# Per-phase gather pacing, and the per-tile final normalisation split into a deferred "last" and "store" step

A Trainium2 kernel in raw Bass, reviewed for correctness before it was run.

## The reference

~~~python
import jax, jax.numpy as jnp
from jax import lax
import numpy as np
D_MODEL = 1024
BATCH = 1
SEQ = 512
DEPTH = 1
EPS = 1e-6
N_MEM = 256
BRANCH_WIDTH = 512
N_BRANCH = 3
HG_HEADS = 4
HG_DK = 128
HG_DV = 128
HG_WIDTH = HG_HEADS * HG_DV
HG_CHUNK = 64
SC_WIDTH = BRANCH_WIDTH
SC_KERNEL = 3
MX_HEADS = 4
MX_HD = 128
MX_WIDTH = MX_HEADS * MX_HD
IN_SPLITS = tuple(BRANCH_WIDTH * i for i in range(1, 10))
IN_COLS = 9 * BRANCH_WIDTH + N_BRANCH * D_MODEL
PEER_HEADS = 8
PEER_NKEYS = 128
PEER_N = PEER_NKEYS * PEER_NKEYS
PEER_DQ = 256
PEER_TOPK = 16
PEER_TOKEN_BLOCK = 128
kernel_name = "hybrid_hgrn2_shortconv_memattn_peer_encoder"
def rms_norm(x, g):
    xf = x.astype(jnp.float32)
    y = xf * lax.rsqrt(jnp.mean(xf * xf, axis=-1, keepdims=True) + EPS)
    return (y * g.astype(jnp.float32)).astype(x.dtype)
def hgrn2_chunk_scan(q, k, v, log_f):
    B, S, H, _ = q.shape
    C = HG_CHUNK
    n = S // C
    to_chunks = lambda t: t.reshape(B, n, C, H, t.shape[-1]).transpose(0, 3, 1, 2, 4)
    q, k, v, log_f = map(to_chunks, (q, k, v, log_f))
    G = jnp.cumsum(log_f, axis=3)
    G_ref = G[:, :, :, C // 2 - 1:C // 2, :]
    q_r = q * jnp.exp(G - G_ref)
    k_r = k * jnp.exp(G_ref - G)
    scores = jnp.einsum('bhncd,bhnsd->bhncs', q_r, k_r)
    mask = jnp.tril(jnp.ones((C, C), dtype=bool))
    intra = jnp.einsum('bhncs,bhnse->bhnce', jnp.where(mask, scores, 0.0), v)
    G_last = G[:, :, :, -1:, :]
    dS = jnp.einsum('bhncd,bhnce->bhnde', k * jnp.exp(G_last - G), v)
    decay = jnp.exp(G_last[:, :, :, 0, :])
    def step(S_prev, inp):
        dS_c, dec_c = inp
        return dec_c[..., None] * S_prev + dS_c, S_prev
    S0 = jnp.zeros((B, H, q.shape[-1], v.shape[-1]), jnp.float32)
    _, S_start = lax.scan(step, S0, (jnp.moveaxis(dS, 2, 0), jnp.moveaxis(decay, 2, 0)))
    S_start = jnp.moveaxis(S_start, 0, 2)
    inter = jnp.einsum('bhncd,bhnde->bhnce', q * jnp.exp(G), S_start)
    o = intra + inter
    return o.transpose(0, 2, 3, 1, 4).reshape(B, S, H, v.shape[-1])
def hgrn2_direction(q, v, z, lb, reverse):
    B, S = z.shape[:2]
    zf = z.astype(jnp.float32)
    log_f = jnp.log(lb + (1.0 - lb) * jax.nn.sigmoid(zf))
    k = (1.0 - lb) * jax.nn.sigmoid(-zf)
    heads = lambda t: t.reshape(B, S, HG_HEADS, HG_DK)
    args = (heads(q), heads(k), v.reshape(B, S, HG_HEADS, HG_DV), heads(log_f))
    if reverse:
        args = tuple(jnp.flip(t, axis=1) for t in args)
    o = hgrn2_chunk_scan(*args)
    return jnp.flip(o, axis=1) if reverse else o
def token_mixers(h, mem, w_in, lb, hg_norm_g, sc_conv_w, mem_norm_g, w_mem_kv, w_branch, w_out):
    B, S, _ = h.shape
    proj = h @ w_in
    hq, hi, hf_fwd, hf_bwd, hg, sb, sc, sh, mq, gates = jnp.split(proj, IN_SPLITS, axis=-1)
    q = jax.nn.silu(hq.astype(jnp.float32))
    v = hi.astype(jnp.float32)
    o = hgrn2_direction(q, v, hf_fwd, lb[0], False) + hgrn2_direction(q, v, hf_bwd, lb[1], True)
    o = o * lax.rsqrt(jnp.mean(o * o, axis=-1, keepdims=True) + EPS)
    y_hg = (o.reshape(B, S, HG_WIDTH) * hg_norm_g.astype(jnp.float32)
            * jax.nn.silu(hg.astype(jnp.float32))).astype(h.dtype)
    u = sc * sh
    conv = lax.conv_general_dilated(u, sc_conv_w[:, None, :], window_strides=(1,), padding='SAME',
                                    dimension_numbers=('NWC', 'WIO', 'NWC'),
                                    feature_group_count=SC_WIDTH)
    y_sc = sb * conv
    m = rms_norm(mem, mem_norm_g)
    mk, mv = jnp.split(m @ w_mem_kv, 2, axis=-1)
    qh = mq.reshape(B, S, MX_HEADS, MX_HD)
    kh = mk.reshape(B, N_MEM, MX_HEADS, MX_HD)
    vh = mv.reshape(B, N_MEM, MX_HEADS, MX_HD)
    logits = jnp.einsum('bshd,bmhd->bhsm', qh, kh).astype(jnp.float32) * (MX_HD ** -0.5)
    p = jax.nn.softmax(logits, axis=-1).astype(h.dtype)
    y_mx = jnp.einsum('bhsm,bmhd->bshd', p, vh).reshape(B, S, MX_WIDTH)
    branches = jnp.stack([y_hg, y_sc, y_mx], axis=2)
    projected = jnp.einsum('bsnc,ncd->bsnd', branches, w_branch)
    gate = jax.nn.sigmoid(gates.reshape(B, S, N_BRANCH, D_MODEL))
    merged = jnp.sum(gate * projected, axis=2)
    return merged @ w_out
def peer(h, w_q, sub_keys, u, v):
    B, S, D = h.shape
    T = B * S
    hf = h.reshape(T, D)
    q = (hf @ w_q).reshape(T, PEER_HEADS, 2, PEER_DQ // 2).astype(jnp.float32)
    s = jnp.einsum('thpd,hpkd->thpk', q, sub_keys.astype(jnp.float32))
    top_s, top_i = lax.top_k(s, PEER_TOPK)
    cand_s = (top_s[:, :, 0, :, None] + top_s[:, :, 1, None, :]).reshape(T, PEER_HEADS, -1)
    cand_i = (top_i[:, :, 0, :, None] * PEER_NKEYS + top_i[:, :, 1, None, :]).reshape(T, PEER_HEADS, -1)
    best_s, best_pos = lax.top_k(cand_s, PEER_TOPK)
    expert_idx = jnp.take_along_axis(cand_i, best_pos, axis=-1)
    gate = jax.nn.softmax(best_s, axis=-1).astype(h.dtype)
    nb = T // PEER_TOKEN_BLOCK
    def block(args):
        xb, idxb, gb = args
        ub = jnp.take(u, idxb, axis=0)
        act = jax.nn.gelu(jnp.einsum('td,thkd->thk', xb, ub), approximate=False)
        vb = jnp.take(v, idxb, axis=0)
        return jnp.einsum('thk,thkd->td', gb * act, vb)
    out = lax.map(block, (hf.reshape(nb, PEER_TOKEN_BLOCK, D),
                          expert_idx.reshape(nb, PEER_TOKEN_BLOCK, PEER_HEADS, PEER_TOPK),
                          gate.reshape(nb, PEER_TOKEN_BLOCK, PEER_HEADS, PEER_TOPK)))
    return out.reshape(B, S, D)
def setup_inputs(seed: int = 0) -> dict:
    key = jax.random.key(seed)
    ks = jax.random.split(key, 20)
    f32 = jnp.float32
    nrm = lambda k, shape, scale: jax.random.normal(k, shape, f32) * scale
    gain = lambda k, shape: 1.0 + 0.05 * jax.random.normal(k, shape, f32)
    return {
        "x": nrm(ks[0], (BATCH, SEQ, D_MODEL), 1.0),
        "mem": nrm(ks[1], (BATCH, N_MEM, D_MODEL), 1.0),
        "norm_mix_g": gain(ks[2], (DEPTH, D_MODEL)),
        "w_in": nrm(ks[3], (DEPTH, D_MODEL, IN_COLS), D_MODEL ** -0.5),
        "hg_lb": nrm(ks[4], (DEPTH + 1, 2, HG_WIDTH), 0.1),
        "hg_norm_g": gain(ks[5], (DEPTH, HG_WIDTH)),
        "sc_conv_w": nrm(ks[6], (DEPTH, SC_KERNEL, SC_WIDTH), SC_KERNEL ** -0.5),
        "mem_norm_g": gain(ks[7], (DEPTH, D_MODEL)),
        "w_mem_kv": nrm(ks[8], (DEPTH, D_MODEL, 2 * MX_WIDTH), D_MODEL ** -0.5),
        "w_branch": nrm(ks[9], (DEPTH, N_BRANCH, BRANCH_WIDTH, D_MODEL), BRANCH_WIDTH ** -0.5),
        "w_out": nrm(ks[10], (DEPTH, D_MODEL, D_MODEL), D_MODEL ** -0.5),
        "norm_ffn_g": gain(ks[11], (DEPTH, D_MODEL)),
        "peer_w_q": nrm(ks[12], (DEPTH, D_MODEL, PEER_HEADS * PEER_DQ), D_MODEL ** -0.5),
        "peer_sub_keys": nrm(ks[13], (DEPTH, PEER_HEADS, 2, PEER_NKEYS, PEER_DQ // 2), (PEER_DQ // 2) ** -0.5),
        "peer_u": nrm(ks[14], (DEPTH, PEER_N, D_MODEL), D_MODEL ** -0.5),
        "peer_v": nrm(ks[15], (DEPTH, PEER_N, D_MODEL), D_MODEL ** -0.5),
        "final_norm_g": gain(ks[16], (D_MODEL,)),
    }
def reference(x, mem, norm_mix_g, w_in, hg_lb, hg_norm_g, sc_conv_w, mem_norm_g, w_mem_kv,
              w_branch, w_out, norm_ffn_g, peer_w_q, peer_sub_keys, peer_u, peer_v, final_norm_g):
    lb_table = jnp.cumsum(jax.nn.softmax(hg_lb.astype(jnp.float32), axis=0), axis=0)
    for l in range(DEPTH):
        h = rms_norm(x, norm_mix_g[l])
        x = x + token_mixers(h, mem, w_in[l], lb_table[l], hg_norm_g[l], sc_conv_w[l],
                             mem_norm_g[l], w_mem_kv[l], w_branch[l], w_out[l])
        h = rms_norm(x, norm_ffn_g[l])
        x = x + peer(h, peer_w_q[l], peer_sub_keys[l], peer_u[l], peer_v[l])
    return rms_norm(x, final_norm_g)
_drawn_inputs = setup_inputs
def setup_inputs(seed=0):
    import zlib
    import numpy as np
    out = dict(_drawn_inputs(seed))
    spreads = {}
    factors = {'hg_lb': 8.0,
     'hg_norm_g': 4.009,
     'mem_norm_g': 8.0,
     'norm_ffn_g': 8.0,
     'peer_w_q': 4.457,
     'peer_sub_keys': 4.439,
     'peer_u': 4.87,
     'peer_v': 4.419}
    for name, (base, spread) in spreads.items():
        noise = np.random.default_rng([zlib.crc32(name.encode()), seed]).standard_normal(out[name].shape)
        drawn = base * np.exp(spread * noise) if base else spread * noise
        out[name] = __import__('jax').numpy.asarray(drawn.astype(out[name].dtype))
    for name, factor in factors.items():
        out[name] = (out[name] * factor).astype(out[name].dtype)
    return out
~~~

## The kernel before

This version passed the check below.

Parts that the change does not touch are left out, as marked.

~~~python
from contextlib import ExitStack
import numpy as np
import concourse.bass as bass
from concourse import mybir
F32 = mybir.dt.float32
U32 = mybir.dt.uint32
BF16 = mybir.dt.bfloat16
ALU = mybir.AluOpType
ACT = mybir.ActivationFunctionType
AX_X = mybir.AxisListType.X
P = 128
T = 512
D = 1024
KD = D // P
NT = T // P
HALF = 256
TPH = HALF // P
HALVES = T // HALF
NMEM = 256
H = 4
CH = 64
NCH = T // CH
BW = 512
BC = BW // P
EPS = 1e-6
NEG = -3.0e38
HP = 16
PH = 8
NK = 128
TOP = 16
SLOTS = PH * TOP
RING = 6
GROUP = 2
QH = 8
HQ = PH // QH
SHARE = {"best": 2.5, "look": 2.5, "conv": 2.6, "mq": 2.6, "branch": 3.8, "logits": 2.0, "norm_att": 0.0, "values": 2.0, "hg": 3.0, "turn_p": 2.0, "hg_mul": 0.0,
         "wout": 2.6, "ffn": 2.0, "turn": 1.5, "query": 2.6, "keys": 1.0}
GROUP_SLOTS = 10
EARLY_END = 122
WSLOTS = 4
WCOLS = 256
CAND_ROWS = ((0, 1, 16), (1, 1, 8), (2, 1, 5), (3, 1, 4), (4, 4, 3), (8, 8, 1))
NCAND = sum(ni * nj for _, ni, nj in CAND_ROWS)
COL_Q, COL_V, COL_F, COL_B, COL_HG, COL_SB, COL_SC, COL_SH, COL_MQ, COL_GATE = (BW * i for i in range(10))
C_ID, C_ONE, C_IOTA = 0, 128, 256
C_N = C_IOTA + NCAND
S_MF, S_MB, S_KEEP = 0, 128, 256
S_N = S_KEEP + T
V_MIX, V_MEM, V_LB, V_HG, V_CONV = 0, 8, 16, 32, 36
V_N = 48
BRANCH_ORDER = (1, 2, 0)
def constants():
    c, m = np.zeros((P, C_N), np.float32), np.zeros((P, S_N), np.float32)
    c[:, C_ID:C_ID + P] = np.eye(P)
    c[:, C_ONE:C_ONE + P] = 1.0
    s, t = np.arange(P)[:, None], np.arange(P)[None, :]
    same = s // CH == t // CH
    m[:, S_MF:S_MF + P] = same & (s <= t)
    m[:, S_MB:S_MB + P] = same & (s >= t)
    m[:, S_KEEP:S_KEEP + T] = np.arange(T) % CH != 0
    c[:, C_IOTA:] = np.arange(NCAND)
    return c, m
def plan():
    steps = [("norm_mem",), ("square_in",), ("kv", 0), ("norm_in",), ("kv", 1), ("kv", 2), ("kv", 3)]
    steps += [("z", d, b) for d in range(2) for b in range(2)]
    steps += [("q", b) for b in range(2)] + [("v", b) for b in range(2)]
    def mixers(f):
        conv = [("conv", f, ch // 2, ch % 2, w) for ch in range(BC) for w in "ChB"]
        mq = [("mq", f, h // 2, h % 2) for h in range(H)]
        att = [("logits", f, 0)]
        for h in range(H):
            att += [("norm_att", f, h), ("hg", f, h // 2, h % 2), ("turn_p", f, h)]
            att += [("logits", f, h + 1)] if h + 1 < H else []
            att += [("hg_mul", f, h), ("values", f, h)]
        br = {n: [("branch", f, n, b, c) for b in range(4) for c in range(2)] for n in range(3)}
        return conv, mq, att, br
    def tail(f):
        return [("wout", f, b, t) for b in range(4) for t in range(TPH)] + [("ffn", f)], \
            [("turn", f, t) for t in range(TPH)]
    def scores(f, g):
        return [s for b in range(HQ * g, HQ * (g + 1)) for s in (("query", f, b, 0), ("query", f, b, 1), ("keys", f, b))]
    def topk(t, g):
        return [("best", t, g), ("look", t, g)]
    conv, mq, att, br = mixers(0)
    side = conv + mq + br[1]
    for s in [("logf",)] + [s for h in range(H) for s in (("elem", h, 0), ("elem", h, 1), *["side"] * 4, ("intra", h, 0),
                                                          "side", ("intra", h, 1), "side", ("o", h))]:
        if s != "side":
            steps.append(s)
        elif side:
            steps.append(side.pop(0))
    end, turns = tail(0)
    steps += side + att + br[2] + br[0] + end
    steps.append(("open", 0))
    steps += turns + scores(0, 0) + topk(0, 0)
    def mixed(main, other, every):
        out, other = [], list(other)
        for i, s in enumerate(main):
            out.append(s)
            if (i + 1) % every == 0 and other:
                out.append(other.pop(0))
        return out + other
    first = [[s for s in scores(0, g) + topk(0, g)] for g in range(1, QH)]
    conv, mq, att, br = mixers(1)
    end, turns = tail(1)
    early = mixed(conv + br[1], [s for g in range(QH) for s in topk(1, g)], 1)
    for h in range(H):
        att.insert(att.index(("logits", 1, 0)) if h == 0 else att.index(("norm_att", 1, h - 1)), mq[h])
    rest = att + br[2] + br[0] + end + turns + scores(1, 0) + topk(2, 0)
    more = [[s for s in scores(1, g) + topk(2, g)] for g in range(1, QH)]
    more.append([s for g in range(QH) for s in topk(3, g)])
    slot = 0
    pending = []
    def gather(n):
        nonlocal slot
        while n > 0:
            t, k = divmod(slot, SLOTS)
            m = min(n, SLOTS - k)
            steps.append(("gather", t, k, m))
            slot, n = slot + m, n - m
            steps.extend(pending)
            pending.clear()
            if k + m == SLOTS:
                steps.append(("drain", t))
                if t + 1 < NT:
                    steps.append(("open", t + 1))
                    pending.append(("last", t))
                else:
                    steps.append(("last", t))
    def spread(todo, until):
        start, done, whole = slot, 0.0, sum(SHARE[s[0]] for s in todo)
        for s in todo:
            done += SHARE[s[0]]
            n = round(done / whole * (until - start)) + start - slot
            gather(min(n - n % 2, 4))
            steps.append(s)
    for g in range(1, QH):
        spread(first[g - 1], GROUP_SLOTS * g)
    spread(early, EARLY_END)
    spread(rest, TPH * SLOTS - 4)
    gather(TPH * SLOTS - slot)
    for g in range(1, QH):
        spread(more[g - 1], TPH * SLOTS + GROUP_SLOTS * g)
    spread(more[-1], (TPH + 1) * SLOTS - 4)
    for t in range(NT):
        for g in range(QH):
            seen = sum(s[3] for s in steps[:steps.index(("look", t, g))] if s[0] == "gather")
            assert seen <= t * SLOTS + g * (SLOTS // QH), (t, g, seen)
    assert all(steps.index(("best", 1, g)) < steps.index(("mq", 1, 0, 0)) for g in range(QH))
    assert steps.index(("open", 1)) < steps.index(("wout", 1, 0, 0))
    while slot < NT * SLOTS:
        gather(SLOTS - slot % SLOTS)
    return steps
def tensor_order(steps):
    steps = [s for s in steps if s[0] not in ("best", "look")]
    i = 0
    while i < len(steps) - 1:
        a, b = steps[i:i + 2]
        if a[0] == "gather" and a[3] <= RING and (chunks_of(b) or b[0] in ("logits", "turn_p", "values")):
            steps[i:i + 2] = b, a
            i += 1
        i += 1
    return steps
def chunks_of(step):
    k = step[0]
    if k in ("norm_in", "norm_mem"):
        return [("B" if k == "norm_in" else "A", step)]
    if k == "kv":
        return [("A", (*step, c)) for c in range(2)]
    if k in ("z", "q"):
        return [("A", (*step, c)) for c in range(2)]
    if k == "v":
        return [("A", (*step, t)) for t in range(NT)]
    if k == "conv":
        return [("A" if step[4] == "C" else "B", step)]
    if k in ("mq", "query"):
        return [("A", step)]
    if k == "branch":
        return [("A", (*step, "gate")), ("B", (*step, "br"))]
    if k == "hg":
        return [("A", (*step, "z")), ("A", (*step, "ss"))]
    if k == "wout":
        return [("B", step)]
    if k in ("turn", "keys"):
        return [("A", (*step, g)) for g in range(2)]
    return []
def weights_of(step):
    k = step[0]
    if k == "kv":
        return [("kv", 0, D, WCOLS * step[1], WCOLS)]
    if k == "z":
        return [("in", 0, D, (COL_F, COL_B)[step[1]] + WCOLS * step[2], WCOLS)]
    if k == "q":
        return [("in", 0, D, COL_Q + WCOLS * step[1], WCOLS)]
    if k == "v":
        return [("in", 0, D, COL_V + WCOLS * step[1], WCOLS)]
    if k == "conv":
        return [("in", 0, D, {"C": COL_SC, "h": COL_SH, "B": COL_SB}[step[4]] + WCOLS * step[2], WCOLS)]
    if k == "mq":
        return [("in", 0, D, COL_MQ + WCOLS * step[2], WCOLS)]
    if k == "hg":
        return [("in", 0, D, COL_HG + WCOLS * step[2], WCOLS)]
    if k == "branch":
        _, _, n, b, _ = step
        return [("in", 0, D, COL_GATE + D * n + WCOLS * b, WCOLS), ("br", BW * n, BW, WCOLS * b, WCOLS)]
    if k == "wout":
        return [("out", 0, D, WCOLS * step[2], WCOLS)]
    if k == "query":
        return [("pq", 0, D, WCOLS * step[2], WCOLS)]
    return []
def build(nc, a, out):
    steps = plan()
    order = {"A": [], "B": []}
    blocks, block_of = [], {}
    block_end = []
    numbers = {}
    for s in steps:
        order_of_step = chunks_of(s)
        for r, key in order_of_step:
            order[r].append(key)
        for i, w in enumerate(weights_of(s)):
            half = s[1] if len(s) > 1 and s[0] not in ("kv", "z", "q", "v") else None
            b = numbers.setdefault((half, w), len(blocks))
            if b == len(blocks):
                blocks.append(w)
                block_end.append(None)
            block_of[s, i] = b
            block_end[b] = order_of_step[-1]
    place = {r: {key: i for i, key in enumerate(o)} for r, o in order.items()}
    with ExitStack() as ctx:
        def sb(name, shape, dt=F32):
            return ctx.enter_context(nc.sbuf_tensor(name, shape, dt))
        def sem(name):
            return ctx.enter_context(nc.semaphore(name))
        cst = sb("cst", [P, C_N])
        ident, ones = cst[:, C_ID:C_ID + P], cst[:, C_ONE:C_ONE + P]
        vec = sb("vec", [P, V_N])
        lbs = sb("lbs", [P, 3, 8])
        eps = sb("eps", [P, 1])
        keys = sb("keys", [P, HP * NK])
        g_ffn = sb("g_ffn", [P, D])
        g_fin = sb("g_fin", [P, D])
        hT = sb("hT", [P, KD, T])
        W = sb("W", [P, WSLOTS, KD * WCOLS])
        mkT = sb("mkT", [P, H, NMEM])
        mv = sb("mv", [P, NMEM // P, BW])
        oT = sb("oT", [P, H, T])
        ys = sb("ys", [P, 4096])
        y = [ys[:, n * BC * HALF:(n + 1) * BC * HALF].rearrange("p (c t) -> p c t", c=BC) for n in range(3)]
        score = ys[:, :].rearrange("p (t k) -> p t k", t=TPH)
        mx = sb("mx", [P, KD * HALF])
        merged = mx[:, :].rearrange("p (k t) -> p k t", k=KD)
        mqT = y[2]
        prob = ys[:, 3 * BC * HALF:3 * BC * HALF + 512].rearrange("p (t m) -> p t m", t=TPH)
        probT = ys[:, 3 * BC * HALF + 512:4096].rearrange("p (m t) -> p m t", m=2)
        WIN = HALF + 1
        csb = sb("csb", [P, 2, WIN])
        ub = sb("ub", [P, 2, HALF + 2])
        gsb = sb("gsb", [P, 2, HALF])
        tmp = sb("tmp", [P, 2, HALF])
        qpT = sb("qpT", [P, 2, HALF])
        tiny = sb("tiny", [P, 32])
        acts = sb("acts", [P, 3, RING])
        stage = sb("stage", [P, RING, 1], U32)
        diag = sb("diag", [P, RING, P])
        junk = qpT[:, :, :].rearrange("p c t -> p (c t)").bitcast(BF16)
        AR = RING * 2 * D + NT * D + TPH * D + 3 * HP * TOP + 2 * PH * NCAND + 3 * SLOTS + TOP * NCAND + 2 * NT * SLOTS
        arena = sb("arena", [P, AR])
        at = [0]
        def cut(n):
            at[0] += n
            assert at[0] <= AR, at[0]
            return arena[:, at[0] - n:at[0]]
        sig = cut(2 * H * T).rearrange("p (d h t) -> p d h t", d=2, h=H)
        sgn = cut(2 * H * T).rearrange("p (d h t) -> p d h t", d=2, h=H)
        sqx = arena[:, 0:KD * T].rearrange("p (k t) -> p k t", k=KD)
        memT = arena[:, KD * T:KD * T + KD * NMEM].rearrange("p (k t) -> p k t", k=KD)
# ... lines 278 to 282 left out
        PT = [cut(NT * P) for _ in range(2)]
# ... lines 284 to 292 left out
        cs, ci = (cut(PH * NCAND).rearrange("p (h c) -> p h c", h=PH) for _ in range(2))
        bs, posf = (cut(SLOTS).rearrange("p (h k) -> p h k", h=PH) for _ in range(2))
        pos = cut(SLOTS).bitcast(U32).rearrange("p (h k) -> p h k", h=PH)
        eq = cut(TOP * NCAND).rearrange("p (k c) -> p k c", k=TOP)
        gate = cut(NT * SLOTS).rearrange("p (t s) -> p t s", t=NT)
        idx = cut(NT * SLOTS).bitcast(U32).rearrange("p (t s) -> p t s", t=NT)
        banks = [ctx.enter_context(nc.psum_tensor(f"bank{i}", [P, 512], F32)) for i in range(6)]
        wide = ctx.enter_context(nc.psum_tensor("wide", [P, 1024], F32))
# ... lines 301 to 331 left out
        for f in range(HALVES):
            before = steps[:steps.index(("hg", f, 0, 0))]
            last_before_hg[f] = [key for s in before for r, key in chunks_of(s) if r == "B"][-1]
        full = {"A": A_full, "B": B_full}
# ... lines 336 to 389 left out
        def _(pool):
            def issue(t, k, s, it):
                g = t * SLOTS + k
                pool.wait_ge(used, it * RING + (g + 1))
                col = idx[:, t, bass.ds(it * RING + k, 1)] if not isinstance(it, int) else idx[:, t, k:k + 1]
# ... lines 395 to 397 left out
                pool.indirect_dma_start(ring[:, s, :], None, a["uv"],
                                        bass.IndirectOffsetOnAxis(ap=stage[:, s, :], axis=0)).then_inc(landed[s], 16)
            n = SLOTS // QH
            for t in range(NT):
                for g in range(QH):
                    pool.wait_ge(idx_done, QH * t + g + 1)
                    k = n * g
                    with pool.Fori(0, n // RING) as it:
                        for i in range(RING):
                            issue(t, k + i, (t * SLOTS + k + i) % RING, it)
                    for i in range(n // RING * RING, n):
                        issue(t, k + i, (t * SLOTS + k + i) % RING, 0)
        @block.tensor
        def _(pe):
# ... lines 412 to 425 left out
            def products(t, k, s, it):
                g = t * SLOTS + k
                pe.wait_ge(dia, it * RING + (g + 1))
                for c in range(2):
                    last = mm(wide[:, 512 * c:512 * c + 512], diag[:, s, :], ring[:, s, D + 512 * c:D + 512 * c + 512],
                              start=False, stop=False, skip_group_check=True)
                last.then_inc(used, 1)
            for step in tensor_order(steps):
                kind = step[0]
                pieces = chunks_of(step)
# ... lines 436 to 612 left out
                elif kind == "open":
# ... lines 614 to 623 left out
                    last.then_inc(opened, 1)
                elif kind == "gather":
                    _, t, k, n = step
                    whole = n // RING
                    if whole > 1:
                        with pe.Fori(0, whole) as it:
                            for s in range(RING):
                                products(t, k + s, (t * SLOTS + k + s) % RING, it)
                    else:
                        whole = 0
                    for i in range(whole * RING, n):
                        products(t, k + i, (t * SLOTS + k + i) % RING, 0)
        @block.scalar
        def _(act):
# ... lines 638 to 646 left out
            def gather_body(t, k, n, it):
                g = t * SLOTS + k
                for c in range(0, n, GROUP):
                    m = min(GROUP, n - c)
# ... lines 651 to 662 left out
            for step in steps:
# ... lines 664 to 717 left out
                    af(expn[d][:, :], dref[d][:, :], ACT.Exp, scale=-1.0).then_inc(exps, 1)
                    af(dlast[d][:, :], dlast[d][:, :], ACT.Exp).then_inc(exps, 1)
                    af(cumG[d][:, :], cumG[d][:, :], ACT.Exp).then_inc(exps, 1)
                    act.wait_ge(exps, 4 * u + 1)
                    af(dref[d][:, :], dref[d][:, :], ACT.Exp).then_inc(exps, 1)
                elif kind == "intra":
                    _, h, d = step
                    u = 2 * h + d
                    act.wait_ge(kd_turned, u + 1)
                    act.wait_ge(zero_done, 2)
                    for i in range(2):
                        rows = slice(CH * i, CH * i + CH)
                        last = af(kdn[d][rows, :, i, :], tp[rows, :].rearrange("p (j e) -> p j e", j=NT), ACT.Copy)
                    last.then_inc(kd_copied, 1)
                elif kind == "o":
                    h = step[1]
                    act.wait_ge(o_made, h + 1)
                    af(oT[:, h, :], tp[:, :], ACT.Copy).then_inc(o_kept, 1)
                elif kind == "conv" and step[4] == "C":
                    _, f, b, c, _ = step
                    n = window(f)[1]
                    bank = turn_in(*pieces[0])
                    g = (f * 2 + b) * 2 + c
                    if f:
                        act.wait_ge(y0_done, H * f)
                    if g >= 2:
                        act.wait_ge(y1_done, g - 1)
                    af(csb[:, c, 0:n], bank[:, 0:n], ACT.Copy).then_inc(A_free, 1)
                elif kind == "mq":
                    _, f, b, c = step
                    bank = turn_in(*pieces[0])
                    if f:
                        act.wait_ge(top1_done, QH * TPH * f)
                    af(mqT[:, 2 * b + c, :], bank[:, 0:HALF], ACT.Copy).then_inc(A_free, 1)
                elif kind == "logits":
                    _, f, h = step
                    u = H * f + h
                    act.wait_ge(o_kept, H)
                    act.wait_ge(B_free, n_of("B", last_before_hg[f]))
                    if h >= 2:
                        act.wait_ge(A_full, n_of("A", ("hg", f, (h - 2) // 2, h % 2, "ss")))
                    af(tmp[:, h % 2, :], oT[:, h, f * HALF:(f + 1) * HALF], ACT.Square).then_inc(osq_done, 1)
                    act.wait_ge(mx_done, u + 1)
                    if u >= 1:
                        act.wait_ge(p_turned, u)
                    for t in range(TPH):
                        af(prob[:, t, :], scb[:, t * NMEM:(t + 1) * NMEM], ACT.Exp, scale=float(P) ** -0.5,
                           bias=tiny[:, t:t + 1], accum_out=tiny[:, 4 + t:5 + t]).then_inc(pexp, 1)
                elif kind == "turn_p":
                    _, f, h = step
                    u = H * f + h
                    act.wait_ge(p_turned, u + 1)
                    if u >= 1:
                        act.wait_ge(pv_made, u)
                    af(probT, tp[:, :].rearrange("p (m t) -> p m t", m=2), ACT.Copy).then_inc(pT_done, 1)
                elif kind == "values":
                    _, f, h = step
                    u = H * f + h
                    act.wait_ge(pv_made, u + 1)
                    af(y[2][:, h, :], tp[:, 0:HALF], ACT.Copy).then_inc(y2_done, 1)
                elif kind == "branch":
                    _, f, n, b, c = step
                    bank = turn_in(*pieces[0])
                    before = [k for k in order["B"][:place["B"][pieces[1][1]]] if k[0] == "branch"][-2:]
                    if len(before) == 2:
                        act.wait_ge(B_free, n_of("B", before[0]))
                    if n != BRANCH_ORDER[0]:
                        act.wait_ge(y0_done, H * (f + 1))
                    af(gsb[:, c, :], bank[:, 0:HALF], ACT.Sigmoid).then_inc(A_free, 1)
                elif kind == "hg":
                    _, f, b, c = step
                    h = 2 * b + c
                    if f * H + h >= 2:
                        act.wait_ge(y0_done, f * H + h - 1)
                    bank = turn_in(*pieces[0])
                    af(csb[:, c, 0:HALF], bank[:, 0:HALF], ACT.Silu).then_inc(A_free, 1)
                    bank = turn_in(*pieces[1])
                    af(gsb[:, c, :], bank[:, 0:HALF], ACT.Sqrt, scale=1.0 / P, bias=eps[:, :]).then_inc(A_free, 1)
                elif kind == "ffn":
                    f = step[1]
                    for t in range(TPH):
                        act.wait_ge(B_free, n_of("B", ("wout", f, 3, TPH - 1)))
                        then_wait(af(junk[:, :], x2[:, t, :], ACT.Square, accum_out=tiny[:, 8 + t:9 + t]))
                        af(tiny[:, 10 + t:11 + t], tiny[:, 8 + t:9 + t], ACT.Sqrt, scale=1.0 / D,
                           bias=eps[:, :]).then_inc(ssq_done, 1)
                elif kind == "turn":
                    _, f, t = step
                    for g, (r, key) in enumerate(pieces):
                        bank = turn_in(r, key)
                        af(merged[:, 4 * g:4 * g + 4, t * P:t * P + P], bank[:, :].rearrange("p (k t) -> p k t", k=4),
                           ACT.Copy).then_inc(A_free, 1)
                elif kind == "query":
                    _, f, b, c = step
                    bank = turn_in(*pieces[0])
                    if b or f:
                        act.wait_ge(A_full, n_of("A", ("keys", f, b - 1, c) if b else ("keys", f - 1, HP // 2 - 1, c)))
                    af(qpT[:, c, :], bank[:, 0:HALF], ACT.Copy).then_inc(A_free, 1)
                elif kind == "keys":
                    _, f, b = step
                    for c, (r, key) in enumerate(pieces):
                        hp = 2 * b + c
                        bank = turn_in(r, key)
                        af(score[:, :, hp * NK:hp * NK + NK], bank[:, 0:TPH * P].rearrange("p (t k) -> p t k", t=TPH),
                           ACT.Copy).then_inc(A_free, 1)
                elif kind == "look":
                    _, t, g = step
                    bq = bs[:, HQ * g:HQ * (g + 1), :]
                    act.wait_ge(gd_done, QH * t + g + 1)
                    af(bq, bq, ACT.Exp).then_inc(ge_done, 1)
                elif kind == "gather":
                    _, t, k, n = step
                    act.wait_ge(gate_done, QH * t + (k + n - 1) // (SLOTS // QH) + 1)
                    whole = n // RING
                    if whole > 1:
                        with act.Fori(0, whole) as it:
                            gather_body(t, k, RING, it)
                    else:
                        whole = 0
                    if n > whole * RING:
                        gather_body(t, k + whole * RING, n - whole * RING, 0)
                elif kind == "last":
                    t = step[1]
                    act.wait_ge(drained, t + 1)
                    then_wait(af(junk[:, :], h2[:, t, :], ACT.Square, accum_out=tiny[:, 16:17]))
                    af(tiny[:, 17:18], tiny[:, 16:17], ACT.Sqrt, scale=1.0 / D, bias=eps[:, :]).then_inc(fsq, 1)
                    act.wait_ge(fdone, t + 1)
                    act.dma_start(outn[t], h2[:, t, :]).then_inc(out_done, 16)
            act.wait_ge(out_done, 16 * NT)
        @block.vector
        def _(dve):
            done = [0]
            ve = nc.vector
            def tick(ins):
                done[0] += 1
                ins.then_inc(v_ord, 1)
            def settle():
                dve.wait_ge(v_ord, done[0])
            def link(ins):
                tick(ins)
                settle()
            def turn_in(r, key):
                dve.wait_ge(full[r], n_of(r, key))
                return bank_of(r, key)
            def dots(t, k, n, it):
                for i in range(n):
                    g = t * SLOTS + k + i
                    s = g % RING
                    dve.wait_ge(landed[s], it * 16 + land_count(g))
                    ve.tensor_tensor_reduce(ring[:, s, 0:D], ring[:, s, 0:D], h2[:, t, :], 1.0, 0.0, ALU.mult, ALU.add,
                                            acts[:, 0, s:s + 1]).then_inc(dot, 1)
            for step in steps:
                kind = step[0]
                pieces = chunks_of(step)
                if kind == "norm_mem":
                    dve.wait_ge(c_in, 32)
                    l0, l1 = vec[:, V_LB:V_LB + 8], vec[:, V_LB + 8:V_LB + 16]
                    ve.memset(eps[:, :], EPS).then_inc(eps_done, 1)
                    link(ve.tensor_tensor(lbs[:, 2, :], l0, l1, ALU.max))
                    ve.tensor_tensor(lbs[:, 0, :], l0, lbs[:, 2, :], ALU.subtract).then_inc(lb_diff, 1)
                    ve.tensor_tensor(lbs[:, 1, :], l1, lbs[:, 2, :], ALU.subtract).then_inc(lb_diff, 1)
                if kind in ("norm_in", "norm_mem"):
                    src_t, n, g0, dn = (hT, T, V_MIX, h_done) if kind == "norm_in" else (memT, NMEM, V_MEM, m_done)
                    r, key = pieces[0]
                    bank = turn_in(r, key)
                    dve.wait_ge(root, 1 + (kind == "norm_in"))
                    link(ve.reciprocal(bank[:, 0:n], bank[:, 0:n]))
                    for k in range(KD):
                        last = ve.scalar_tensor_tensor(out=src_t[:, k, :], in0=src_t[:, k, :], scalar=vec[:, g0 + k:g0 + k + 1],
                                                       in1=bank[:, 0:n], op0=ALU.mult, op1=ALU.mult)
                        last.then_inc(dn, 1)
                    if r == "B":
                        dve.wait_ge(h_done, KD)
                        dve.sem_inc(B_free, 1)
                elif step == ("z", 0, 0):
                    dve.wait_ge(hc_in, 16)
                    dve.wait_ge(lb_exp, 1)
                    link(ve.tensor_tensor(lbs[:, 2, :], lbs[:, 0, :], lbs[:, 1, :], ALU.add))
                    link(ve.reciprocal(lbs[:, 2, :], lbs[:, 2, :]))
                    link(ve.tensor_tensor(lbs[:, 0, :], lbs[:, 0, :], lbs[:, 2, :], ALU.mult))
                    ve.tensor_scalar(lbs[:, 1, :], lbs[:, 0, :], -1.0, 1.0, ALU.mult, ALU.add).then_inc(lb_done, 1)
                    for d in range(2):
                        tick(ve.memset(PT[d][:, :], 0.0))
                    for d in range(2):
                        ve.memset(kdn[d][:, :, :, :], 0.0).then_inc(zero_done, 1)
                    ve.memset(ub[:, :, :], 0.0).then_inc(zero_done, 1)
                elif kind == "elem":
                    _, h, d = step
                    u = 2 * h + d
                    dve.wait_ge(logf_done, u + 1)
                    dve.wait_ge(A_free, n_of("A", ("q", 1, 1)))
                    if h >= 1:
                        dve.wait_ge(o_made, h)
                    lf = sig[:, d, h, :]
                    G = cumG[d]
                    if d == 0:
                        link(ve.tensor_tensor_scan(G[:, :], hcst[:, S_KEEP:S_KEEP + T], lf, 0.0, ALU.mult, ALU.add))
                    else:
                        link(ve.tensor_tensor_scan(G[:, ::-1], hcst[:, S_KEEP:S_KEEP + T], lf[:, ::-1], 0.0, ALU.mult, ALU.add))
                    mid, end = (CH // 2 - 1, CH - 1) if d == 0 else (CH // 2, 0)
                    Gc = G[:, :].rearrange("p (n c) -> p n c", c=CH)
                    ve.tensor_tensor(dref[d][:, :].rearrange("p (n c) -> p n c", c=CH), Gc,
                                     Gc[:, :, mid:mid + 1].to_broadcast([P, NCH, CH]), ALU.subtract).then_inc(dsub, 1)
                    ve.tensor_tensor(dlast[d][:, :].rearrange("p (n c) -> p n c", c=CH),
                                     Gc[:, :, end:end + 1].to_broadcast([P, NCH, CH]), Gc, ALU.subtract).then_inc(dsub, 1)
                    lb1 = lbs[:, 1, 4 * d + h:4 * d + h + 1]
                    k_ = sgn[:, d, h, :]
                    dve.wait_ge(exps, 4 * u + 1)
                    ve.scalar_tensor_tensor(out=expn[d][:, :], in0=k_, scalar=lb1, in1=expn[d][:, :],
                                            op0=ALU.mult, op1=ALU.mult).then_inc(prods, 1)
                    dve.wait_ge(exps, 4 * u + 2)
                    ve.scalar_tensor_tensor(out=dlast[d][:, :], in0=k_, scalar=lb1, in1=dlast[d][:, :],
                                            op0=ALU.mult, op1=ALU.mult).then_inc(prods, 1)
                    dve.wait_ge(exps, 4 * u + 4)
                    tick(ve.tensor_copy(decay[d][:, :], Gc[:, :, end]))
                    ve.tensor_tensor(dref[d][:, :], dref[d][:, :], qT[:, h, :], ALU.mult).then_inc(prods, 1)
                    settle()
                    ve.tensor_tensor(G[:, :], G[:, :], qT[:, h, :], ALU.mult).then_inc(prods, 1)
                elif kind == "intra":
                    _, h, d = step
                    u = 2 * h + d
                    dve.wait_ge(sc_made, u + 1)
                    settle()
                    m = hcst[:, (S_MF, S_MB)[d]:(S_MF, S_MB)[d] + P].bitcast(U32)
                    ve.copy_predicated(PT[d][:, :].rearrange("p (j t) -> p j t", j=NT),
                                       m.unsqueeze(1).to_broadcast([P, NT, P]),
                                       scb[:, :].rearrange("p (j t) -> p j t", j=NT)).then_inc(sc_masked, 1)
                    dve.wait_ge(ds_made, u + 1)
                    seq = list(range(NCH)) if d == 0 else list(range(NCH - 1, -1, -1))
                    st = state[d]
                    for i in range(NCH - 1):
                        n, nx = seq[i], seq[i + 1]
                        dS = wide[:, n * P:n * P + P]
                        if i == 0:
                            ins = ve.tensor_copy(st[:, nx, :], dS)
                        else:
                            ins = ve.scalar_tensor_tensor(out=st[:, nx, :], in0=st[:, n, :], scalar=decay[d][:, n:n + 1],
                                                          in1=dS, op0=ALU.mult, op1=ALU.add)
                        if i < NCH - 2:
                            link(ins)
                        else:
                            ins.then_inc(st_done, 1)
                elif kind == "conv" and step[4] == "h":
                    _, f, b, c, _ = step
                    t0, n, c0 = window(f)
                    ch = 2 * b + c
                    bank = turn_in(*pieces[0])
                    dve.wait_ge(A_free, n_of("A", (*step[:4], "C")))
                    dve.wait_ge(zero_done, 3)
                    if f == 1 and b == 0:
                        link(ve.memset(ub[:, c, HALF + 1:HALF + 2], 0.0))
                    ve.tensor_tensor(ub[:, c, c0:c0 + n], csb[:, c, 0:n], bank[:, 0:n], ALU.mult).then_inc(B_free, 1)
# ... lines 969 to 1069 left out
                elif kind == "look":
# ... lines 1071 to 1091 left out
                    ve.tensor_tensor(gate[:, t, h0 * TOP:h1 * TOP].rearrange("p (h k) -> p h k", h=HQ), bq,
                                     tiny[:, 24 + h0:24 + h1].unsqueeze(2).to_broadcast([P, HQ, TOP]),
                                     ALU.mult).then_inc(gate_done, 1)
                elif kind == "gather":
                    _, t, k, n = step
                    whole = n // RING
# ... lines 1098 to 1103 left out
                elif kind == "drain":
                    t = step[1]
                    dve.wait_ge(used, RING + (t + 1) * SLOTS)
                    dve.wait_ge(dot, (t + 1) * SLOTS)
                    ve.tensor_copy(h2[:, t, :], wide[:, :]).then_inc(drained, 1)
                elif kind == "last":
# ... lines 1110 to 1114 left out
def kernel(**inp):
# ... lines 1116 to 1133 left out
    args = {k: nc.dram_tensor(f"in_{k}", v_.shape, F32, kind="ExternalInput").ap() for k, v_ in arrays.items()}
    out = nc.dram_tensor("out_y", (1, T, D), F32, kind="ExternalOutput").ap()
# ... lines 1136 to 1139 left out
~~~

## The change

The change retunes how expert gathers interleave with the other work. The first group phase now takes 8 slots per head group, and the later one keeps 10. The end of each token tile is split in two: "last" computes the sum of squares and root, and "store" waits for the scaled tile and issues the output DMA. Both are queued in `pending` and released one entry per gather, so that ScalarE stalls less on `drained` and `fdone` while the next tile's gathers begin.

~~~diff
--- before.py
+++ after.py
@@ -34,9 +34,9 @@
 QH = 8
 HQ = PH // QH
 SHARE = {"best": 2.5, "look": 2.5, "conv": 2.6, "mq": 2.6, "branch": 3.8, "logits": 2.0, "norm_att": 0.0, "values": 2.0, "hg": 3.0, "turn_p": 2.0, "hg_mul": 0.0,
          "wout": 2.6, "ffn": 2.0, "turn": 1.5, "query": 2.6, "keys": 1.0}
-GROUP_SLOTS = 10
+GROUP_SLOTS = (8, 10)
 EARLY_END = 122
 WSLOTS = 4
 WCOLS = 256
 CAND_ROWS = ((0, 1, 16), (1, 1, 8), (2, 1, 5), (3, 1, 4), (4, 4, 3), (8, 8, 1))
@@ -117,40 +117,40 @@
             t, k = divmod(slot, SLOTS)
             m = min(n, SLOTS - k)
             steps.append(("gather", t, k, m))
             slot, n = slot + m, n - m
-            steps.extend(pending)
-            pending.clear()
+            if pending:
+                steps.extend(pending.pop(0))
             if k + m == SLOTS:
                 steps.append(("drain", t))
                 if t + 1 < NT:
                     steps.append(("open", t + 1))
-                    pending.append(("last", t))
+                    pending.extend([[], [("last", t)], [("store", t)]])
                 else:
-                    steps.append(("last", t))
+                    steps.extend([("last", t), ("store", t)])
     def spread(todo, until):
         start, done, whole = slot, 0.0, sum(SHARE[s[0]] for s in todo)
         for s in todo:
             done += SHARE[s[0]]
             n = round(done / whole * (until - start)) + start - slot
             gather(min(n - n % 2, 4))
             steps.append(s)
     for g in range(1, QH):
-        spread(first[g - 1], GROUP_SLOTS * g)
+        spread(first[g - 1], GROUP_SLOTS[0] * g)
     spread(early, EARLY_END)
     spread(rest, TPH * SLOTS - 4)
     gather(TPH * SLOTS - slot)
     for g in range(1, QH):
-        spread(more[g - 1], TPH * SLOTS + GROUP_SLOTS * g)
+        spread(more[g - 1], TPH * SLOTS + GROUP_SLOTS[1] * g)
     spread(more[-1], (TPH + 1) * SLOTS - 4)
     for t in range(NT):
         for g in range(QH):
             seen = sum(s[3] for s in steps[:steps.index(("look", t, g))] if s[0] == "gather")
             assert seen <= t * SLOTS + g * (SLOTS // QH), (t, g, seen)
     assert all(steps.index(("best", 1, g)) < steps.index(("mq", 1, 0, 0)) for g in range(QH))
     assert steps.index(("open", 1)) < steps.index(("wout", 1, 0, 0))
     while slot < NT * SLOTS:
-        gather(SLOTS - slot % SLOTS)
+        gather(RING if pending else SLOTS - slot % SLOTS)
     return steps
 def tensor_order(steps):
     steps = [s for s in steps if s[0] not in ("best", "look")]
     i = 0
@@ -839,8 +839,10 @@
                     t = step[1]
                     act.wait_ge(drained, t + 1)
                     then_wait(af(junk[:, :], h2[:, t, :], ACT.Square, accum_out=tiny[:, 16:17]))
                     af(tiny[:, 17:18], tiny[:, 16:17], ACT.Sqrt, scale=1.0 / D, bias=eps[:, :]).then_inc(fsq, 1)
+                elif kind == "store":
+                    t = step[1]
                     act.wait_ge(fdone, t + 1)
                     act.dma_start(outn[t], h2[:, t, :]).then_inc(out_done, 16)
             act.wait_ge(out_done, 16 * NT)
         @block.vector
~~~

## The check

The check is the build for the chip, then a run in the instruction-level simulator with its race detector on. The run must end, and the outputs must be finite and agree with the reference within bounds. The ways it can end:

A. it passes
B. a data race: two accesses to the same memory (SBUF, PSUM or DRAM) that nothing orders, a PSUM bank conflict among them
C. a semaphore race: a wait that different increments can meet, or an increment or clear that is not ordered with a wait and can change what the wait sees
D. deadlock or hang: instructions wait on each other for ever, whether the build finds the cycle, the simulator stops, or the run times out
E. NaN or inf turns up in an output or on the way
F. wrong values: finite, but they differ from the reference by more than the check allows
G. a read of memory that was never written or still holds another tile's data, or an access out of bounds
H. the build refuses the kernel: no space, an operand or instruction that the hardware rules do not allow, or a check of the builder such as low-precision accumulation
I. the chip stops the program with an error

## The review, before the run

The riskiest item is the scratch buffer that the moved "last" step writes. `junk = qpT[:, :, :].rearrange("p c t -> p (c t)").bitcast(BF16)` is all of `qpT`: 2·256 fp32 are 2048 bytes, or 1024 bf16, and "last" writes all D = 1024 of them. So "last" must not fall between a query copy and the keys product that reads it.

**Tile 0.** The drain falls at slot 128, early in `rest` (122 to 252). The nearest query steps are `scores(1, 0)` at the end of `rest`, so `qpT` is dead there. Safe.

**Tile 1.** `gather(TPH * SLOTS - slot)` ends at slot 256 and emits drain 1 and open 2. It sets `pending = [[], [last 1], [store 1]]`. Next is `spread(more[0], 266)` over query(1,1,0), query(1,1,1), keys(1,1), best, look, with shares 2.6, 2.6, 1.0, 2.5, 2.5, total 11.2.
- Query c=0: round(2.32) = 2, so two slots are gathered and `[]` is popped. The query step is then appended.
- Query c=1: round(4.64) = 5, less 2 is 3, made even is 2. Two slots are gathered and `("last", 1)` is popped. The query step is then appended.
- Keys: round(5.54) = 6, less 4 is 2. Two slots are gathered and `("store", 1)` is popped. The keys step is then appended.

ScalarE therefore runs these in order:
1. It copies query c=0 into `qpT[:, 0, :]`.
2. It runs a gather.
3. It runs `af(junk[:, :], h2[:, t, :], ACT.Square, ...)` over both halves of `qpT`.
4. It copies query c=1, which restores only `qpT[:, 1, :]`.

The keys product for hp = 2, tokens 256 to 511, then takes packed bf16 squares of h2 as its query. Before the change, "last" was released by the first gather, ahead of query c=0, so the buffer was free.

**Race or wrong value.**
- After `tensor_order`, store 1 stands between gather(2,4,2) and keys, so that gather is not swapped behind keys. TensorE therefore waits `pe.wait_ge(dia, ...)` for slots 260 and 261 before keys.
- VectorE's gather visibly makes only the dots, so the diagonals should come from ScalarE's `gather_body`, which is partly hidden. ScalarE reaches that gather after the Square, which is under `then_wait`. That orders the overwrite before the keys read.
- The copy and the Square are on one engine, with a gather between them whose dependent steps should need self-waits.
- The old keys(1,0) reads are closed by `drained`, which rests on `used` from later TensorE work.

So the damage is ordered and silent. A race report remains possible through hidden lines.

**Size of the error.** A bf16 pair read as fp32 is finite. Head 1's first-half scores are meaningless for 256 tokens, so top-k picks wrong experts and gates. One of eight PEER heads is wrong for half the sequence, far more than rounding.

**Tiles 2 and 3.** The tail gathers RING slots three times, popping `[]`, last 2 and store 2, then 110 slots. No query remains. Safe.

**Assertions in `plan`.**
- 8·g is at most 16·g for tile 0.
- Early work stops by 122, below 128.
- Tile 2 sees at most 256 + 10·g.
- best(1,g) still precedes mq(1,0,0).
- The order of the steps that have chunks or weights is unchanged, so weight blocks and bank places are too.

**Semaphores.** `fsq`, `fdone` and `out_done` still get the same number of increments per tile. Each store(t) precedes last(t+1), so `tiny[:, 16:18]` is not reused before VectorE finishes. The final wait is still 16·NT.

**Deadlock.** VectorE's "last" needs `fsq` from ScalarE's "last", which comes before the store that waits `fdone`. The query c=1 between them needs only TensorE work whose diagonals were made earlier. `used` and `dia` counts do not depend on how gathers are cut. "store" has no chunks, and no printed branch of the other engines takes it, so they should skip it.

Least trust: `("last", 1)` between the two query(1,1) steps, through the alias of `junk` and `qpT`.

Chances: A 5%, B 9%, C 1%, D 3%, E 1%, F 79%, G 1%, H 1%, I 0%.

Forecast: F.

## The result

The version gave wrong values.

~~~text
output 0 (1, 512, 1024): relative error 3.509e-01 (under 2e-2 is asked for); farthest at (0, 469, 894): -1.2373995780944824 for 3.5822160243988037
~~~

## The repair

A later version passed the same check. Against the failing version:

~~~diff
--- before.py
+++ after.py
@@ -29,19 +29,19 @@
 NK = 128
 TOP = 16
 SLOTS = PH * TOP
 RING = 6
 GROUP = 2
 QH = 8
 HQ = PH // QH
 SHARE = {"best": 2.5, "look": 2.5, "conv": 2.6, "mq": 2.6, "branch": 3.8, "logits": 2.0, "norm_att": 0.0, "values": 2.0, "hg": 3.0, "turn_p": 2.0, "hg_mul": 0.0,
          "wout": 2.6, "ffn": 2.0, "turn": 1.5, "query": 2.6, "keys": 1.0}
-GROUP_SLOTS = (8, 10)
+GROUP_SLOTS = (10, 10)
 EARLY_END = 122
 WSLOTS = 4
 WCOLS = 256
 CAND_ROWS = ((0, 1, 16), (1, 1, 8), (2, 1, 5), (3, 1, 4), (4, 4, 3), (8, 8, 1))
 NCAND = sum(ni * nj for _, ni, nj in CAND_ROWS)
 COL_Q, COL_V, COL_F, COL_B, COL_HG, COL_SB, COL_SC, COL_SH, COL_MQ, COL_GATE = (BW * i for i in range(10))
 C_ID, C_ONE, C_IOTA = 0, 128, 256
 C_N = C_IOTA + NCAND
 S_MF, S_MB, S_KEEP = 0, 128, 256
@@ -97,34 +97,34 @@
         out, other = [], list(other)
         for i, s in enumerate(main):
             out.append(s)
             if (i + 1) % every == 0 and other:
                 out.append(other.pop(0))
         return out + other
     first = [[s for s in scores(0, g) + topk(0, g)] for g in range(1, QH)]
     conv, mq, att, br = mixers(1)
     end, turns = tail(1)
-    early = mixed(conv + br[1], [s for g in range(QH) for s in topk(1, g)], 1)
+    early = mixed(conv, [s for g in range(QH) for s in topk(1, g)], 1)
     for h in range(H):
         att.insert(att.index(("logits", 1, 0)) if h == 0 else att.index(("norm_att", 1, h - 1)), mq[h])
-    rest = att + br[2] + br[0] + end + turns + scores(1, 0) + topk(2, 0)
+    rest = att + br[1] + br[2] + br[0] + end + turns + scores(1, 0) + topk(2, 0)
     more = [[s for s in scores(1, g) + topk(2, g)] for g in range(1, QH)]
     more.append([s for g in range(QH) for s in topk(3, g)])
     slot = 0
     pending = []
     def gather(n):
         nonlocal slot
         while n > 0:
             t, k = divmod(slot, SLOTS)
             m = min(n, SLOTS - k)
             steps.append(("gather", t, k, m))
             slot, n = slot + m, n - m
-            if pending:
+            if pending and [s[0] for s in steps if s[0] not in ("gather", "drain", "open", "last", "store")][-1] != "query":
                 steps.extend(pending.pop(0))
             if k + m == SLOTS:
                 steps.append(("drain", t))
                 if t + 1 < NT:
                     steps.append(("open", t + 1))
                     pending.extend([[], [("last", t)], [("store", t)]])
                 else:
                     steps.extend([("last", t), ("store", t)])
     def spread(todo, until):
@@ -775,19 +775,19 @@
                     u = H * f + h
                     act.wait_ge(pv_made, u + 1)
                     af(y[2][:, h, :], tp[:, 0:HALF], ACT.Copy).then_inc(y2_done, 1)
                 elif kind == "branch":
                     _, f, n, b, c = step
                     bank = turn_in(*pieces[0])
                     before = [k for k in order["B"][:place["B"][pieces[1][1]]] if k[0] == "branch"][-2:]
                     if len(before) == 2:
                         act.wait_ge(B_free, n_of("B", before[0]))
-                    if n != BRANCH_ORDER[0]:
+                    if ("hg_mul", f, H - 1) in steps[:steps.index(step)]:
                         act.wait_ge(y0_done, H * (f + 1))
                     af(gsb[:, c, :], bank[:, 0:HALF], ACT.Sigmoid).then_inc(A_free, 1)
                 elif kind == "hg":
                     _, f, b, c = step
                     h = 2 * b + c
                     if f * H + h >= 2:
                         act.wait_ge(y0_done, f * H + h - 1)
                     bank = turn_in(*pieces[0])
                     af(csb[:, c, 0:HALF], bank[:, 0:HALF], ACT.Silu).then_inc(A_free, 1)
~~~

## Which parts matter

Each of these was run through the same check:

- only the part of the repair at lines 38 to 38 (from `GROUP_SLOTS = (8, 10)`) of the failing version: gave wrong values, as before
- only the part of the repair at lines 106 to 109 (from `early = mixed(conv + br[1], [s for g in range(QH) for s in topk(1, g)]`) of the failing version: gave wrong values, as before
- only the part of the repair at lines 121 to 121 (from `if pending:`) of the failing version: passed the check
- only the part of the repair at lines 784 to 784 (from `if n != BRANCH_ORDER[0]:`) of the failing version: gave wrong values, as before

## Why

**The alias.** ScalarE's scratch output for "last" is the query buffer: `junk = qpT[:, :, :].rearrange("p c t -> p (c t)").bitcast(BF16)`. `qpT` holds 2·256 fp32, or 1024 bf16, per partition. The squaring `af(junk[:, :], h2[:, t, :], ACT.Square, accum_out=tiny[:, 16:17])` writes D = 1024 values, so it overwrites both halves. No semaphore marks `qpT` as holding a live query against this write. Only the position of "last" in the step list protects it.

**What the change moved.** Before, `steps.extend(pending)` released "last" at the first gather after a drain. The new code releases one entry per gather from `pending.extend([[], [("last", t)], [("store", t)]])`, so "last" falls after the second gather.

After tile 1 drains at slot 256, `more[0]` is spread over 10 slots with shares 2.6, 2.6, 1.0, 2.5 and 2.5, 11.2 in all:

1. gather(2,0,2) pops `[]`; then query(1,1,0).
2. gather(2,2,2) pops ("last", 1); then query(1,1,1).
3. gather(2,4,2) pops ("store", 1); then keys(1,1).

ScalarE copies the c = 0 query into `qpT[:, 0, :]`, writes bf16 squares over the whole buffer, and copies the c = 1 query into `qpT[:, 1, :]`. Half 0 is never restored. The keys product for hp = 2 reads bf16 pairs as fp32, and head 1 picks wrong experts and gates for tokens 256 to 511. The farthest element, (0, 469, 894), is one of those tokens.

The size fits too. Suppose the PEER term dominates the output, the eight heads contribute about equally, and the wrong head is unrelated to the right one. Then the error is about sqrt(0.5 · 2/8) = 0.354, against 3.509e-01. This is an estimate, since the check's norm is not shown.

**The repair.** The part at `if pending:` passed alone. It holds an entry back while the newest step, other than gather, drain, open, last and store, is a query. The first gather still pops `[]`, because the step before it is a look. The next two gathers follow queries and pop nothing. The fourth follows keys and pops ("last", 1); the fifth follows best and pops ("store", 1).

ScalarE's keys step takes both result banks through `turn_in` before it reaches "last", so TensorE has by then read `qpT`. ScalarE's `turn_in` is left out; VectorE's waits on `full[r]`. The next query copy comes after "last". This cures the fault rather than hiding it, although the alias remains and still depends on step order.

**The other parts gave wrong values alone, for reasons the code shows.**
- `GROUP_SLOTS = (10, 10)` changes only the first phase; the phase after slot 256 had 10 already.
- Moving `br[1]` out of `early` reorders work before slot 256.
- The new `y0_done` condition selects the same branch steps as the old one in the failing order, where only `br[1]` precedes the last `hg_mul`. It belongs with the move of `br[1]`.

**Not settled.** Most of the gather body on ScalarE and the keys code on TensorE are left out, so the exact semaphores that place the Square before the keys read are not visible. The run ended with wrong values and no race was reported. Giving the Square a scratch buffer of its own should also remove the fault, if SBUF has the 2048 bytes per partition to spare; this was not run.

## On a chip

The same harm should come on a chip: ScalarE's own instruction order puts the Square after the first query copy and nothing rewrites that half before the keys step, so the keys product would use finite garbage and the output would be wrong without an error. This rests on the kernel's code; no chip run is shown.

## The review in hindsight

The review was right in both letter and cause. The deciding step was to treat `junk` as all of `qpT` and then count the gathers from slot 256 with real shares: "Two slots are gathered and `("last", 1)` is popped. The query step is then appended." That placed "last" between the two query steps. The review then saw that the second copy "restores only `qpT[:, 1, :]`".

It also named the damage correctly as head 1 for 256 tokens, and the reported token 469 lies among them. It cleared the change from 10 to 8 slots and the split of "store" from "last". The runs of parts agree on the first: with `GROUP_SLOTS = (8, 10)` kept, the release condition alone passed.

Its argument that the overwrite is ordered, and hence silent, leaned on ScalarE's gather body, which is mostly left out. It said so and kept a chance for a race. No real flaw shows.

## What to carry to other kernels

When a step is moved later in a schedule, list every buffer it writes, scratch outputs and bitcast views included, and check that no other user's data is live there at the new place. A scratch alias protected only by step order has no semaphore to guard it, so a small delay can spoil values while no race is reported. Where a generator places steps by rounding and counting, work the list out with real numbers around each place the moved step can land: here tile 0's "last" was harmless and tile 1's was not.
